# A change to a kernel

A Trainium2 kernel in raw Bass. Each change is traced through the code before it is run; then its result is given, and at the end why.

## The inputs

From the reference program:

~~~python
D_MODEL = 1024
BATCH = 1
SEQ = 512
DEPTH = 2
N_A_LAYERS = DEPTH // 2
N_B_LAYERS = DEPTH - N_A_LAYERS
CONV_WIDTH = 3
N_HEADS = 16
HEAD_DIM = D_MODEL // N_HEADS
N_KV_HEADS = 4
GQA_GROUP = N_HEADS // N_KV_HEADS
CMP_BLOCK = 32
CMP_STRIDE = 16
CMP_HIDDEN = 4 * HEAD_DIM
SEL_BLOCK = 64
SEL_TOP = 16
WINDOW = 512
Q_BLOCK = 128
N_EXPERTS = 16
N_GROUPS = 4
EXPERTS_PER_GROUP = N_EXPERTS // N_GROUPS
TOP_K = 2
D_FF_EXPERT = D_MODEL // 2
ALPHA = (2 * DEPTH) ** 0.25
BETA = (8 * DEPTH) ** -0.25
LN_EPS = 1e-5
NEG = -1e30
FORCE = 1e9
kernel_name = "hybrid_shortconv_nsa_yoco_moe"
_drawn_inputs = setup_inputs
def setup_inputs(seed: int = 0) -> dict:
    key = jax.random.key(seed)
    ks = jax.random.split(key, 24)
    f32 = jnp.float32
    D = D_MODEL
    nrm = lambda k, shape, s: jax.random.normal(k, shape, f32) * s
    gate_pattern = jnp.repeat(jnp.array([0.0, 0.0, 1.0, 0.0, 0.0, 1.0], f32), D)
    return {
        "x": nrm(ks[0], (BATCH, SEQ, D), 1.0),
        "c": nrm(ks[1], (BATCH, D), 1.0),
        "ada_w": nrm(ks[2], (DEPTH, D, 6 * D), 0.1 * D ** -0.5),
        "ada_b": gate_pattern[None, :] + nrm(ks[3], (DEPTH, 6 * D), 0.02),
        "ln_g": 1.0 + nrm(ks[4], (DEPTH, 2, D), 0.02),
        "ln_b": nrm(ks[5], (DEPTH, 2, D), 0.02),
        "conv_w_in": nrm(ks[6], (N_A_LAYERS, D, 3 * D), D ** -0.5),
        "conv_w": nrm(ks[7], (N_A_LAYERS, CONV_WIDTH, D), CONV_WIDTH ** -0.5),
        "conv_b": nrm(ks[8], (N_A_LAYERS, D), 0.02),
        "conv_w_out": nrm(ks[9], (N_A_LAYERS, D, D), BETA * D ** -0.5),
        "w_kv": nrm(ks[10], (D, 6 * N_KV_HEADS * HEAD_DIM), D ** -0.5),
        "cmp_pe": nrm(ks[11], (2, CMP_BLOCK, HEAD_DIM), 0.02),
        "cmp_w1": nrm(ks[12], (2, CMP_BLOCK * HEAD_DIM, CMP_HIDDEN), (CMP_BLOCK * HEAD_DIM) ** -0.5),
        "cmp_b1": nrm(ks[13], (2, CMP_HIDDEN), 0.02),
        "cmp_w2": nrm(ks[14], (2, CMP_HIDDEN, HEAD_DIM), CMP_HIDDEN ** -0.5),
        "cmp_b2": nrm(ks[15], (2, HEAD_DIM), 0.02),
        "w_qg": nrm(ks[16], (N_B_LAYERS, D, N_HEADS * HEAD_DIM + 3 * N_HEADS), D ** -0.5),
        "b_g": nrm(ks[17], (N_B_LAYERS, 3 * N_HEADS), 0.02),
        "w_o": nrm(ks[18], (N_B_LAYERS, N_HEADS * HEAD_DIM, D), BETA * (N_HEADS * HEAD_DIM) ** -0.5),
        "router_w": nrm(ks[19], (D, N_EXPERTS), D ** -0.5),
        "router_bias": nrm(ks[20], (N_EXPERTS,), 0.01),
        "w_gu": nrm(ks[21], (DEPTH, N_EXPERTS, D, 2 * D_FF_EXPERT), D ** -0.5),
        "w_down": nrm(ks[22], (DEPTH, N_EXPERTS, D_FF_EXPERT, D), BETA * D_FF_EXPERT ** -0.5),
    }
def setup_inputs(seed=0):
    import zlib
    import numpy as np
    out = dict(_drawn_inputs(seed))
    spreads = {}
    factors = {'cmp_pe': 13.681, 'cmp_b1': 5.288, 'cmp_b2': 4.704, 'b_g': 26.675}
    for name, (base, spread) in spreads.items():
        noise = np.random.default_rng([zlib.crc32(name.encode()), seed]).standard_normal(out[name].shape)
        drawn = base * np.exp(spread * noise) if base else spread * noise
        out[name] = __import__('jax').numpy.asarray(drawn.astype(out[name].dtype))
    for name, factor in factors.items():
        out[name] = (out[name] * factor).astype(out[name].dtype)
    return out
~~~

## The kernel

This version passes the check below. Parts that the changes do not touch are left out, as marked.

~~~python
from contextlib import ExitStack
import concourse.bass as bass
from concourse import mybir
F32 = mybir.dt.float32
F32R = mybir.dt.float32r
BF16 = mybir.dt.bfloat16
U32 = mybir.dt.uint32
ALU = mybir.AluOpType
ACT = mybir.ActivationFunctionType
AX_X = mybir.AxisListType.X
P = 128
BANK = 512
D = 1024
SEQ = 512
DEPTH = 2
KD = D // P
TT = SEQ // P
NH, HD, NKV = 16, 64, 4
GQA = NH // NKV
NCMP, CMP_STRIDE, CMP_BLOCK = 31, 16, 32
NE, NG, EPG, FF = 16, 4, 4, 512
# ... lines 22 to 25 left out
NRAW = 6
NSPLIT = 3
NADA = 4
CAP = 128
# ... lines 30 to 43 stand in the diff
            for i in range(2) for kh in range(2)]
    qw = [w_qg[0].rearrange("(k p) n -> p k n", p=P)[:, :, g * 2 * P:(g + 1) * 2 * P] for g in range(NKV)]
    ow = [cols4(w_o[0], kh, n * BANK) for n in range(2) for kh in range(2)]
    B_CONV = 0
    B_COUT = B_CONV + len(conv_in)
# ... lines 49 to 58 left out
    with ExitStack() as ctx:
# ... lines 60 to 64 left out
        def at(name, shape, dt, offset):
            return nc.alloc_sbuf_tensor_at(name, shape, dt, offset=offset)
# ... lines 67 to 73 left out
        class Count:
            pool = {}
            def __init__(self, name, total=0):
                if name not in Count.pool:
                    Count.pool[name] = [sem(name), 0]
                self.sem, self.base = Count.pool[name]
                Count.pool[name][1] += total
            def at(self, value):
                return self.sem, self.base + value
# ... lines 83 to 87 left out
        KB = 1024
        X0 = region(16416)
        U0 = region(32 * KB)
        V0 = region(32 * KB)
        S0 = region(40 * KB + 128)
        A0 = region(12 * KB)
        rows = at("rows", [P, 3, D], F32, A0)
        ident = new("ident", [P, P], F32)
        identb = new("identb", [P, P], BF16)
        ones_col = new("ones_col", [P, 1], F32)
# ... lines 98 to 100 left out
        small = new("small", [P, P], F32)
        silu_c = new("silu_c", [P, KD], F32)
# ... lines 103 to 110 left out
        acol = new("acol", [P, KD], F32)
        bcol = new("bcol", [P, KD], F32)
        rbias = new("rbias", [P, NE], F32)
        xt = at("xt", [P, TT, D], F32, X0)
        z = at("z", [P, 4, SEQ + 2], F32, X0)
        ct = at("ct", [P, 4, SEQ], F32, X0 + 4 * (SEQ + 2) * 4)
        u_hi = at("u_hi", [P, KD, SEQ], F32R, U0)
        u_lo = at("u_lo", [P, KD, SEQ], F32R, U0 + 16 * KB)
        u_t = at("u_t", [P, KD, SEQ], F32, U0 + 16 * KB)
        v_hi = at("v_hi", [P, KD, SEQ], F32R, V0)
        v_lo = at("v_lo", [P, KD, SEQ], F32R, V0 + 16 * KB)
        ada = at("ada", [P, NADA, D], F32, S0)
        acc = at("acc", [P, 2, D], F32, S0 + 16 * KB)
        bias0 = at("bias0", [P, D], F32, S0 + 24 * KB)
        modrow = at("modrow", [P, D], F32, S0 + 28 * KB)
# ... lines 126 to 135 stand in the diff
        hi_done, lo_done, blk_used = sem("hi_done"), sem("lo_done"), sem("blk_used")
        x_in = sem("x_in")
        small_clear, small_in, small_t, small_ready = (sem("small_clear"), sem("small_in"),
                                                       sem("small_t"), sem("small_ready"))
        silu_ready = sem("silu_ready")
        const_step, const_v = sem("const_step"), sem("const_v")
# ... lines 142 to 146 left out
        stored = sem("stored")
# ... lines 148 to 156 stand in the diff
        def row_slot(key):
            return ROW_SLOT[key[0], key[2]]
        def row_count(key):
            return sum(row_slot(k) == row_slot(key) for k in row_plan[:R[key]])
        def row(key):
            return rows[:, row_slot(key), :]
        def wait_row(eng, key):
            eng.wait_ge(row_in[row_slot(key)], 16 * (row_count(key) + 1))
        def row_free(eng, *keys):
            for key in keys:
                eng.sem_inc(row_used[row_slot(key)], 1)
        def load_block(sp, b, src):
            if b >= NRAW:
                sp.wait_ge(blk_used, b - NRAW + 1)
            sp.dma_start(shape_block(raw[:, b % NRAW, :], src), src).then_inc(raw_in[b % NRAW], 16)
        def split_hi(act, b):
            act.wait_ge(raw_in[b % NRAW], 16 * (b // NRAW + 1))
            if b >= NSPLIT:
                act.wait_ge(blk_used, b - NSPLIT + 1)
            nc.scalar.activation(w_hi[:, b % NSPLIT, :], raw[:, b % NRAW, :], ACT.Copy).then_inc(hi_done, 1)
        def split_lo(dve, b):
            dve.wait_ge(hi_done, b + 1)
            s = b % NRAW
            nc.vector.tensor_tensor(w_lo[:, s, :], raw[:, s, :], w_hi[:, b % NSPLIT, :].bitcast(F32),
                                    ALU.subtract).then_inc(lo_done, 1)
        def mm3(o, lh, ll, rh, rl, start, stop):
            nc.tensor.matmul(o, lh, rl, start=start, stop=False)
            nc.tensor.matmul(o, ll, rh, start=False, stop=False)
            return nc.tensor.matmul(o, lh, rh, start=False, stop=stop)
# ... lines 186 to 190 left out
        def small_loads(eng):
            eng.wait_ge(small_clear, 1)
            half_swap = cmp_pe.rearrange("i (a h) d -> (i a) h d", h=2)
            for dst, src in (
                    (small_rows[C_CW:C_CW + 24, :], conv_w[0].rearrange("w (k p) -> (w k) p", p=P)),
# ... lines 196 to 207 stand in the diff
            pool.wait_ge(const_step, 2)
            nc.gpsimd.affine_select(out=ident[:], in_=ident[:], compare_op=ALU.not_equal, fill=1.0, base=0,
                                    pattern=[[-1, P]], channel_multiplier=1).then_inc(const_step, 1)
# ... lines 211 to 224 left out
        class AdaPass:
            def __init__(self, j0, j1, ring, accs, bias, row_, n_ring, n_acc):
                self.j0, self.j1, self.ring, self.accs, self.bias, self.row = j0, j1, ring, accs, bias, row_
                self.n_ring, self.n_acc = n_ring, n_acc
                n = j1 - j0
                self.loaded = [Count(f"ada{j0}_in{i}", 16 * n * KD // n_ring) for i in range(n_ring)]
                self.cleared = Count("ada_cleared", n if bias is None else 1)
# ... lines 232 to 238 stand in the diff
            n = j - s.j0
# ... lines 240 to 252 left out
        def mod_store(pool, s, j):
            pool.wait_ge(*s.row_made.at(2 * (j - s.j0 + 1)))
            row_ap = s.row[0:1, (j - s.j0) % s.n_acc, :] if s.bias is None else s.row[0:1, :]
            pool.dma_start(scratch["mods"][j:j + 1, :], row_ap).then_inc(s.stored.sem, 16)
        def mod_stored(pool, j):
            s = ada_a if j < ada_a.j1 else ada_b2
            pool.wait_ge(*s.stored.at(16 * (j - s.j0 + 1 if j < ada_a.j1 else 4)))
# ... lines 260 to 274 left out
        def ada_macs(dve, s, t0, n):
            for t in range(t0, min(t0 + n, (s.j1 - s.j0) * KD)):
# ... lines 277 to 280 left out
                if k == 0:
# ... lines 282 to 287 stand in the diff
                nc.vector.scalar_tensor_tensor(out=a, in0=s.ring[:, t % s.n_ring, :], scalar=silu_c[:, k:k + 1],
                                               in1=a if k or s.bias is None else s.bias[:], op0=ALU.mult,
                                               op1=ALU.add).then_inc(s.mac.sem, 1)
        def mod_sums(pe, s, j, banks):
            n = j - s.j0
            pe.wait_ge(*s.mac.at((n + 1) * KD))
            if n >= 1:
                pe.wait_ge(*s.row_made.at(2 * n))
            for h in range(2):
                m = nc.tensor.matmul(banks[h][0:1, :], ones_col[:, 0:1],
                                     s.accs[:, n % s.n_acc, h * BANK:(h + 1) * BANK], start=True, stop=True)
            m.then_inc(s.summed.sem, 1)
        def mod_rows(act, s, j, banks):
            n = j - s.j0
            act.wait_ge(*s.summed.at(n + 1))
            if n >= 1:
                act.wait_ge(*s.stored.at(16 * n))
            dst = s.row[0:1, n % s.n_acc, :] if s.bias is None else s.row[0:1, :]
            for h in range(2):
                nc.scalar.activation(dst[:, h * BANK:(h + 1) * BANK], banks[h][0:1, :],
                                     ACT.Copy).then_inc(s.row_made.sem, 1)
        class Turn:
            def __init__(self, ready=None, banks=(4, 5, 6, 7), split=True):
                self.banks = banks
                self.ready = ready or Count("turn_ready", TT)
                self.turned = Count("turn_turned", 2 * TT)
                self.hi, self.lo = Count("turn_hi", 2 * TT), Count("turn_lo", 2 * TT * split)
        def turn_pe(pe, s, src, i):
            pe.wait_ge(*s.ready.at(i + 1))
            for h in range(2):
                n = 2 * i + h
                if n >= 4:
                    pe.wait_ge(*s.lo.at(n - 3))
                for q in range(4):
                    t = nc.tensor.transpose(bank[s.banks[n % 4]][:, q * P:(q + 1) * P],
                                            src[:, (4 * h + q) * P:(4 * h + q + 1) * P], ident[:])
                t.then_inc(s.turned.sem, 1)
        def turn_act(act, s, dst_hi, i):
            for h in range(2):
                n = 2 * i + h
                act.wait_ge(*s.turned.at(n + 1))
                nc.scalar.activation(dst_hi[:, 4 * h:4 * h + 4, i * P:(i + 1) * P],
                                     bank[s.banks[n % 4]][:].rearrange("p (k t) -> p k t", k=4),
                                     ACT.Copy).then_inc(s.hi.sem, 1)
# ... lines 332 to 370 left out
        def turn_dve(dve, s, dst_hi, dst_lo, i):
            for h in range(2):
                n = 2 * i + h
                dve.wait_ge(*s.hi.at(n + 1))
                part = (slice(None), slice(4 * h, 4 * h + 4), slice(i * P, (i + 1) * P))
                nc.vector.tensor_tensor(dst_lo[part], bank[s.banks[n % 4]][:].rearrange("p (k t) -> p k t", k=4),
                                        dst_hi[part].bitcast(F32), ALU.subtract).then_inc(s.lo.sem, 1)
# ... lines 378 to 384 left out
            m = nc.vector.scalar_tensor_tensor(out=u, in0=row(("mod", l, sc)), scalar=1.0, in1=xt[:, i, :],
                                               op0=ALU.add, op1=ALU.mult)
            link(dve, dve_n, dve_step, m)
            m = nc.vector.tensor_tensor(u, u, row(("mod", l, sh)), ALU.add).then_inc(s.ready.sem, 1)
# ... lines 389 to 430 left out
        def norm_last_dve(dve, s, i):
# ... lines 432 to 441 left out
            nc.vector.scalar_tensor_tensor(out=xt[:, i, :], in0=xt[:, i, :], scalar=ln_mv[:, i, 3:4],
# ... lines 443 to 455 stand in the diff
                    pe.wait_ge(lo_done, b + 1)
                    if kh == 0:
                        free(n)
                    wh = w_hi[:, b % NSPLIT, :].rearrange("p (k n) -> p k n", k=4)
# ... lines 460 to 462 left out
                    for i in range(TT):
                        if n == 1 and kh == 0 and i == TT - 1:
                            pe.wait_ge(*moes[0].pre.at(1))
                        for kk in range(4):
                            k = 4 * kh + kk
                            t = slice(i * P, (i + 1) * P)
                            m = mm3(bank[s.banks[4 * n + i]][:], v_hi[:, k, t], v_lo[:, k, t], wh[:, kk, :], wl[:, kk, :],
# ... lines 470 to 475 stand in the diff
                wait_row(dve, ln.gate)
            if i < TT - 1:
                dve.wait_ge(*s.mm.at((TT - 1) * n + i + 1))
# ... lines 479 to 486 left out
                                           op0=ALU.mult, op1=ALU.add).then_inc(s.res.sem, 1)
# ... lines 488 to 529 stand in the diff
                        for m in range(4):
                            conv_product(act, g, m)
# ... lines 532 to 539 stand in the diff
                            act.wait_ge(conv_z, q + 1)
                            nc.scalar.activation(ct[:, m, :], z[:, m, 2:2 + SEQ], ACT.Identity,
                                                 bias=small[:, C_CB + q:C_CB + q + 1],
                                                 scale=small[:, C_CW + 16 + q:C_CW + 17 + q]).then_inc(conv_t, 1)
                    if part == 2:
                        for m in range(4):
                            q = 4 * half + m
# ... lines 547 to 567 stand in the diff
                        conv_product(dve, g, m)
# ... lines 569 to 575 stand in the diff
                            q = 4 * half + m
# ... lines 577 to 585 left out
                if kh == 1 and part == 2:
                    for m in range(4):
                        q = 4 * half + m
# ... lines 589 to 594 stand in the diff
            split_hi(act, b0 + 2 + NSPLIT)
# ... lines 596 to 602 left out
        def front_dve(dve, s, proj, b0, times):
            l, ln = s.l, s.ln0
            split_lo(dve, b0 + NSPLIT)
            dve.wait_ge(*s.logit.at(1))
# ... lines 607 to 613 stand in the diff
            link(dve, dve_n, dve_step, nc.vector.scalar_tensor_tensor(out=bcol[:], in0=sc, scalar=1.0, in1=b,
                                                                      op0=ALU.add, op1=ALU.mult))
            nc.vector.tensor_tensor(bcol[:], bcol[:], sh, ALU.add).then_inc(s.pre.sem, 1)
            nc.vector.tensor_tensor(rws[:], rw[:], bc(acol[:], [P, KD, NE], 2), ALU.mult).then_inc(s.pre.sem, 1)
            dve.wait_ge(*s.pre.at(2))
# ... lines 619 to 633 stand in the diff
            for i in range(TT):
                proj_residual(dve, proj, ln, 0, i)
            split_lo(dve, b0 + 2 + NSPLIT)
            for i in range(TT):
# ... lines 638 to 642 left out
                if i == TT - 1:
# ... lines 644 to 656 stand in the diff
                                     scratch["mods"][mod_order.index((l, SH2)), :], ln_g[l, 0], ln_b[l, 0],
                                     ln_g[l, 1], ln_b[l, 1])):
# ... lines 659 to 665 stand in the diff
                pool.wait_ge(*s.pre.at(5))
# ... lines 667 to 692 left out
        def rnew(name, shape, dt=F32):
# ... lines 694 to 696 left out
            here = rat[0]
# ... lines 698 to 707 stand in the diff
        oh1 = rnew("oh1", [P, TT, NE])
# ... lines 709 to 724 left out
        class Moe:
# ... lines 726 to 732 stand in the diff
                self.listed, self.logit = Count("moe_listed", 3), Count("moe_logit", 2)
# ... lines 734 to 746 left out
        moes = [Moe(l) for l in range(DEPTH)]
        def bc(ap, shape, axis):
            return ap.unsqueeze(axis).to_broadcast(shape)
        def router_pe(pe, s, proj, i):
# ... lines 751 to 757 left out
            for k in range(KD):
                if k % 4 == 0:
                    pe.wait_ge(*s.turn.hi.at(2 * i + k // 4 + 1))
                m = nc.tensor.matmul(o, u_t[:, k, t], rws[:, k, :], start=False, stop=(k == KD - 1))
# ... lines 762 to 768 stand in the diff
# ... lines 769 to 774 left out
        def route_dve(dve, s):
            def go(ins):
                link(dve, dve_n, dve_step, ins)
            V = nc.vector
            full, grp = [P, TT, NE], [P, TT, NG]
            dve.wait_ge(*s.logit.at(2))
            lg = bank[s.proj_banks[4]][:, 0:TT * NE].rearrange("p (i e) -> p i e", e=NE)
            go(V.tensor_reduce(col[:, 0, :], lg, AX_X, ALU.max))
            V.tensor_tensor(aff[:], lg, bc(col[:, 0, :], full, 2), ALU.subtract).then_inc(s.exp_in.sem, 1)
# ... lines 784 to 917 left out
        def step_load(sp, s, pair, p, first=0, last=False):
# ... lines 919 to 948 left out
        def expert_pe(pe, s, pair, p, last=False):
# ... lines 950 to 983 left out
        def expert_act(act, s, pair, p, last=False):
# ... lines 985 to 1013 left out
        def expert_dve(dve, s, pair, p, last=False):
# ... lines 1015 to 1297 left out
        HC = 2
# ... lines 1299 to 1539 left out
        SCALE = HD ** -0.5
# ... lines 1541 to 1970 left out
        def att_pool(pool):
# ... lines 1972 to 1987 left out
            pool.dma_start(vb2[:], cmp_b2[1].partition_broadcast(P)).then_inc(att_in, 16)
            pool.dma_start(bg[:], b_g[0].partition_broadcast(P)).then_inc(att_in, 16)
            pool.wait_ge(fl_made, 2)
# ... lines 1991 to 1996 stand in the diff
# ... lines 1997 to 2013 left out
            sp.wait_ge(*ada_b2.stored.at(16 * 4))
            for i in range(TT):
                sp.dma_start(xt[:, i, :], scratch["x"][i * P:(i + 1) * P, :]).then_inc(x_back, 16)
# ... lines 2017 to 2027 stand in the diff
                sp.dma_start(scratch[f"y{l}"][(NE - 1) * CAP:NE * CAP, :], x[0, 0:CAP, :]).then_inc(stored, 16)
# ... lines 2029 to 2034 left out
            for i in range(TT):
                sp.wait_ge(*norms[1, 1].done.at(i + 1))
                sp.dma_start(out[0, i * P:(i + 1) * P, :], xt[:, i, :]).then_inc(stored, 16)
            sp.wait_ge(stored, 16 * (TT + DEPTH))
# ... lines 2039 to 2068 stand in the diff
            att_act(act)
            moe_act(act, moes[1])
        @block.vector
        def _(dve):
            nc.vector.memset(small_rows[:], 0.0).then_inc(small_clear, 1)
# ... lines 2074 to 2092 stand in the diff
            front_dve(dve, moes[0], cout, B_COUT, 1)
            moe_dve(dve, moes[0])
            att_dve(dve)
# ... lines 2096 to 2112 stand in the diff
            moe_pe(pe, moes[1], wo)
# ... lines 2114 to 2126 left out
    scratch = {name: nc.dram_tensor(f"scratch_{name}", shape, F32, kind="Internal").ap() for name, shape in
               (("mods", (6 * DEPTH, D)), ("u0", (SEQ, D)), ("u1", (SEQ, D)),
                ("y0", (NE * CAP, D)), ("y1", (NE * CAP, D)), ("x", (SEQ, D)))}
# ... lines 2130 to 2132 left out
~~~

## The check

Each version is built for the chip and then run in the instruction-level simulator with its race detector on. The run must end, and the outputs must be finite and agree with the reference within bounds. A version can fail by a data race, a semaphore race, a deadlock, NaN or inf, wrong values, a read of memory that it has not written, or a refusal by the build. The simulator fills memory that was never written with NaN and refuses most reads of bytes that still belong to an earlier tile.

## Change 1, to the kernel above

~~~diff
--- before.py
+++ after.py
@@ -30,14 +30,14 @@
 LIMIT = CAP
 EBLK = 6
 SH1, SC1, G1, SH2, SC2, G2 = range(6)
-C_CW, C_CB, C_B1, C_B2, C_C, C_PE, C_PES = 0, 24, 32, 36, 37, 45, 77
+C_CW, C_CB, C_B1, C_B2, C_PE, C_PES, C_AB = 0, 24, 32, 36, 45, 77, 109
 def hybrid_trunk(nc, x, c, ada_w, ada_b, ln_g, ln_b, conv_w_in, conv_w, conv_b, conv_w_out,
                  w_kv, cmp_pe, cmp_w1, cmp_b1, cmp_w2, cmp_b2, w_qg, b_g, w_o,
                  router_w, router_bias, w_gu, w_down, out, scratch):
     def cols4(w, kh, c0):
         return w.rearrange("(k p) n -> p k n", p=P)[:, 4 * kh:4 * kh + 4, c0:c0 + BANK]
-    conv_in = [cols4(conv_w_in[0], kh, part * D + half * BANK)
-               for half in range(2) for part in (1, 2, 0) for kh in range(2)]
+    conv_order = [(0, 0), (1, 0), (0, 1), (1, 1)] + [(g, kh) for g in range(2, 6) for kh in range(2)]
+    conv_in = [cols4(conv_w_in[0], kh, (1, 2, 0)[g % 3] * D + g // 3 * BANK) for g, kh in conv_order]
     conv_out = [cols4(conv_w_out[0], kh, n * BANK) for n in range(2) for kh in range(2)]
     kv = [cols4(w_kv, kh, g * BANK) for g in range(3) for kh in range(2)]
     cmp1 = [cmp_w1[i].rearrange("(k p) n -> p k n", p=P)[:, 8 * kh:8 * kh + 8, :]
@@ -126,10 +126,12 @@
         ada2 = at("ada2", [P, NADA, D], F32, w_lo_at)
         acc2 = at("acc2", [P, 4, D], F32, X0)
         us = at("us", [P, 2, D], F32, S0 + 32 * KB)
-        arow = at("arow", [P, D], F32, S0)
-        brow = at("brow", [P, D], F32, S0 + 4 * KB)
-        mod_r = at("mod_r", [6 * KD, P], F32, S0 + 21 * KB)
-        ytmp = at("ytmp", [P, 2, BANK], F32, S0 + 17 * KB)
+        arow = at("arow", [P, D], F32, U0)
+        brow = at("brow", [P, D], F32, U0 + 4 * KB)
+        ytmp = at("ytmp", [P, 2, BANK], F32, U0 + 8 * KB)
+        mod_r = at("mod_r", [6 * KD, P], F32, U0 + 12 * KB)
+        mod_w = at("mod_w", [P, 4, 4, BANK], F32, V0)
+        c_rows = at("c_rows", [KD, P], F32, S0 + 28 * KB)
         small_rows = at("small_rows", [P, P], F32, U0)
         bank = [ctx.enter_context(nc.psum_tensor(f"bank{i}", [P, BANK], F32)) for i in range(8)]
         raw_in = [sem(f"raw_in{i}") for i in range(NRAW)]
@@ -148,9 +150,9 @@
         x_full = sem("x_full")
         row_plan = []
         for l in range(DEPTH):
-            row_plan += [("mod", l, SC1), ("mod", l, SH1), ("mod", l, SC2), ("g", l, 0), ("b", l, 0), ("mod", l, G1),
-                         ("mod", l, G2), ("g", l, 1), ("b", l, 1)]
-        ROW_SLOT = {("mod", SC1): 1, ("mod", SH1): 2, ("mod", SC2): 0, ("g", 0): 1, ("b", 0): 2, ("mod", G1): 0,
+            row_plan += [("mod", l, SC1), ("mod", l, SH1)] if l else []
+            row_plan += [("mod", l, G1), ("g", l, 0), ("b", l, 0), ("mod", l, G2), ("g", l, 1), ("b", l, 1)]
+        ROW_SLOT = {("mod", SC1): 1, ("mod", SH1): 2, ("g", 0): 1, ("b", 0): 2, ("mod", G1): 0,
                     ("mod", G2): 0, ("g", 1): 1, ("b", 1): 2}
         mod_order = [(l, v) for l in range(DEPTH) for v in (SC1, SH1, G1, SC2, SH2, G2)]
         R = {k: i for i, k in enumerate(row_plan)}
@@ -196,12 +198,14 @@
                     (small_rows[C_CB:C_CB + 8, :], conv_b[0].rearrange("(k p) -> k p", p=P)),
                     (small_rows[C_B1:C_B1 + 4, :], cmp_b1.rearrange("i (h p) -> (i h) p", p=P)),
                     (small_rows[C_B2:C_B2 + 1, 0:HD], cmp_b2[0:1, :]),
-                    (small_rows[C_C:C_C + KD, :], c[0].rearrange("(k p) -> k p", p=P)),
+                    (small_rows[C_AB:C_AB + KD, :], ada_b[0, SC1 * D:(SC1 + 1) * D].rearrange("(k p) -> k p", p=P)),
+                    (small_rows[C_AB + KD:C_AB + 2 * KD, :],
+                     ada_b[0, SH1 * D:(SH1 + 1) * D].rearrange("(k p) -> k p", p=P)),
                     (small_rows[C_PE:C_PE + 32, :], cmp_pe.rearrange("i (a h) d -> (i a) (h d)", h=2)),
                     (small_rows[C_PES:C_PES + 32, 0:HD], half_swap[:, 1, :]),
                     (small_rows[C_PES:C_PES + 32, HD:P], half_swap[:, 0, :])):
                 eng.dma_start(dst, src).then_inc(small_in, 16)
-        N_SMALL = 8
+        N_SMALL = 9
         def constants(pool):
             nc.gpsimd.memset(ident[:], 0.0).then_inc(const_step, 1)
             nc.gpsimd.memset(ones_b[:], 1.0).then_inc(const_step, 1)
@@ -232,7 +236,86 @@
                 self.bias_in, self.mac = Count(f"ada{j0}_bias_in", 16 * n), Count("ada_mac", n * KD)
                 self.summed, self.row_made, self.stored = (Count("mod_sum", n), Count("mod_row", 2 * n),
                                                            Count("mod_stored", 16 * n))
-        ada_a = AdaPass(0, 8, ada, acc, bias0, modrow, NADA, 2)
+        c_in = Count("moe_y_out0", 16)
+        x_in2 = Count("moe_u_out0", 16)
+        pro_in = [Count(f"ada8_in{i}", 32) for i in range(4)]
+        pro_mac, pro_cols, pro_col_made = Count("ada_mac", 4 * KD), Count("mod_sum", 4), Count("mod_row", 4)
+        pro_turned, pro_act, pro_lo = Count("turn_turned", KD), Count("turn_hi", 20), Count("turn_lo", KD)
+        PRO_BANK = (3, 7)
+        def pro_load(sp, n):
+            h, v, part = n // 4, (SC1, SH1)[n // 2 % 2], n % 2
+            if n >= 4:
+                sp.wait_ge(*pro_mac.at(4 * (n - 3)))
+            sp.dma_start(mod_w[:, n % 4, :, :],
+                         ada_w[0, 4 * part * P:4 * (part + 1) * P, v * D + h * BANK:v * D + (h + 1) * BANK]
+                         .rearrange("(k p) n -> p k n", p=P)).then_inc(pro_in[n % 4].sem, 16)
+        def pro_macs(dve, n):
+            h, v, part = n // 4, n // 2 % 2, n % 2
+            a = acc[:, v, h * BANK:(h + 1) * BANK]
+            dve.wait_ge(*pro_in[n % 4].at(16 * (n // 4 + 1)))
+            for kk in range(4):
+                k = 4 * part + kk
+                if k == 0:
+                    m = nc.vector.tensor_scalar(a, mod_w[:, n % 4, kk, :], silu_c[:, 0:1], None, ALU.mult)
+                else:
+                    dve.wait_ge(*pro_mac.at(4 * n + kk))
+                    m = nc.vector.scalar_tensor_tensor(out=a, in0=mod_w[:, n % 4, kk, :], scalar=silu_c[:, k:k + 1],
+                                                       in1=a, op0=ALU.mult, op1=ALU.add)
+                m.then_inc(pro_mac.sem, 1)
+        def pro_cols_pe(pe, h, v):
+            pe.wait_ge(*pro_mac.at(16 * h + 8 * v + 8))
+            for q in range(4):
+                m = nc.tensor.matmul(bank[PRO_BANK[h]][:, 4 * v + q:4 * v + q + 1],
+                                     acc[:, v, (4 * h + q) * P:(4 * h + q + 1) * P], ones_col[:, 0:1], start=True,
+                                     stop=True)
+            m.then_inc(pro_cols.sem, 1)
+        def pro_cols_dve(dve, h, v):
+            dve.wait_ge(*pro_cols.at(2 * h + v + 1))
+            o, ks = bank[PRO_BANK[h]][:, 4 * v:4 * v + 4], slice(4 * h, 4 * h + 4)
+            b = small[:, C_AB + KD * v + 4 * h:C_AB + KD * v + 4 * h + 4]
+            if v == 0:
+                m = nc.vector.scalar_tensor_tensor(out=acol[:, ks], in0=o, scalar=1.0, in1=b, op0=ALU.add, op1=ALU.add)
+            else:
+                m = nc.vector.tensor_tensor(bcol[:, ks], o, b, ALU.add)
+            m.then_inc(pro_col_made.sem, 1)
+        def pro_turn_pe(pe, h):
+            if h == 0:
+                pe.wait_ge(x_in, 16)
+            else:
+                pe.wait_ge(*x_in2.at(16))
+                pe.wait_ge(*pro_act.at(4))
+            for k in range(4 * h, 4 * h + 4):
+                for i in range(TT):
+                    t = nc.tensor.transpose(bank[4 + k % 4][:, i * P:(i + 1) * P], xt[:, i, k * P:(k + 1) * P], ident[:])
+                t.then_inc(pro_turned.sem, 1)
+        def pro_copy_act(act):
+            for k in range(4, KD):
+                act.wait_ge(*pro_turned.at(k + 1))
+                nc.scalar.activation(u_t[:, k, :], bank[4 + k % 4][:], ACT.Copy).then_inc(pro_act.sem, 1)
+        def pro_scale_act(act, h):
+            act.wait_ge(*pro_col_made.at(2 * h + 1))
+            for k in range(4 * h, 4 * h + 4):
+                if h == 0:
+                    act.wait_ge(*pro_turned.at(k + 1))
+                    src = bank[4 + k % 4][:]
+                else:
+                    act.wait_ge(*pro_act.at(8 + k - 3))
+                    src = u_t[:, k, :]
+                nc.scalar.activation(u_t[:, k, :], src, ACT.Copy, scale=acol[:, k:k + 1]).then_inc(pro_act.sem, 1)
+        def pro_hi_act(act, h):
+            act.wait_ge(*pro_col_made.at(2 * h + 2))
+            for k in range(4 * h, 4 * h + 4):
+                act.wait_ge(*pro_act.at(12 * h + k % 4 + 1))
+                nc.scalar.activation(u_hi[:, k, :], u_t[:, k, :], ACT.Identity, bias=bcol[:, k:k + 1]
+                                     ).then_inc(pro_act.sem, 1)
+        def pro_lo_dve(dve, h):
+            dve.wait_ge(*pro_col_made.at(2 * h + 2))
+            for k in range(4 * h, 4 * h + 4):
+                dve.wait_ge(*pro_act.at(12 * h + 4 + k % 4 + 1))
+                nc.vector.scalar_tensor_tensor(out=u_lo[:, k, :], in0=u_t[:, k, :], scalar=bcol[:, k:k + 1],
+                                               in1=u_hi[:, k, :].bitcast(F32), op0=ALU.add, op1=ALU.subtract
+                                               ).then_inc(pro_lo.sem, 1)
+        ada_a = AdaPass(2, 8, ada, acc, bias0, modrow, NADA, 2)
         ada_b2 = AdaPass(8, 12, ada2, acc2, None, acc2, NADA, 4)
         def ada_loads(pool, s, j):
             l, v = mod_order[j]
@@ -282,6 +365,8 @@
                     dve.wait_ge(*s.bias_in.at(16 * (j + 1)))
                     if s.bias is not None and j >= s.n_acc:
                         dve.wait_ge(*s.summed.at(j - s.n_acc + 1))
+                    if s.bias is not None and j == 0:
+                        dve.wait_ge(*pro_cols.at(4))
                 if t:
                     dve.wait_ge(*s.mac.at(t))
                 a = s.accs[:, j % s.n_acc, :]
@@ -443,13 +528,13 @@
                                            in1=row(("b", s.l, s.w)), op0=ALU.mult, op1=ALU.add).then_inc(s.done.sem, 1)
         norms = {(l, w): Norm(l, w) for l in range(DEPTH) for w in range(2)}
         turn_u, turn_moe0, turn_x, turn_q, turn_moe1 = (
-            Turn(), Turn(norms[0, 0].norm, (0, 1, 2, 3), False), Turn(norms[0, 1].norm), Turn(None, (2, 3, 6, 7)),
+            None, Turn(norms[0, 0].norm, (0, 1, 2, 3), False), Turn(norms[0, 1].norm), Turn(None, (2, 3, 6, 7)),
             Turn(norms[1, 0].norm, (0, 1, 2, 7), False))
         class Proj:
             def __init__(self, tag, b0, banks):
                 self.banks = banks
                 self.b0, self.mm, self.res = b0, Count("proj_mm", 2 * (TT - 1)), Count("proj_gated", 2 * TT)
-        def proj_pe(pe, s, b0, free):
+        def proj_pe(pe, s, b0, free, between):
             for n in range(2):
                 for kh in range(2):
                     b = b0 + 2 * n + kh
@@ -470,6 +555,8 @@
                                     start=(k == 0), stop=(k == KD - 1))
                         if kh == 1 and i < TT - 1:
                             m.then_inc(s.mm.sem, 1)
+                        if n == 0 and kh == 1 and i == 1:
+                            between()
                     m.then_inc(blk_used, 1)
         def proj_residual(dve, s, ln, n, i):
             if n == 0 and i == 0:
@@ -488,42 +575,59 @@
         conv_c, conv_z, conv_t, conv_v, conv_hi, conv_lo = (sem("conv_" + n) for n in ("c", "z", "t", "v", "hi", "lo"))
         cout = Proj("cout", B_COUT, range(8))
         N_CIN = len(conv_in)
-        MACS_FIRST, MACS_SLOT = 16, 4
+        MACS = (0, 0, 6, 4, 4, 4, 6, 6, 6, 2, 2, 2)
+        SUM_AT = {5: 2, 6: 3, 8: 4, 9: 5}
+        def conv_bank(g, m):
+            return bank[4 + m if g == 1 else m]
         def conv_product(eng, g, m):
             if m < 3:
                 eng.wait_ge(conv_mm, 3 * g + m + 1)
             else:
-                eng.wait_ge(blk_used, 2 * g + 2)
+                eng.wait_ge(blk_used, conv_order.index((g, 1)) + 1)
         def conv_pe(pe):
             for b in range(N_CIN):
-                g, kh = b // 2, b % 2
-                if b >= 3 and b % 2 == 1:
-                    mod_sums(pe, ada_a, (b + 1) // 2, bank[4:6])
+                g, kh = conv_order[b]
+                if b in SUM_AT:
+                    if b == 5:
+                        pe.wait_ge(conv_z, 4)
+                    mod_sums(pe, ada_a, SUM_AT[b], bank[4:6])
                 pe.wait_ge(lo_done, b + 1)
                 wh = w_hi[:, b % NSPLIT, :].rearrange("p (k n) -> p k n", k=4)
                 wl = w_lo[:, b % NRAW, :].rearrange("p (k n) -> p k n", k=4)
                 for m in range(4):
-                    if kh == 0 and g >= 1:
-                        pe.wait_ge((conv_c, conv_z, conv_v)[(g - 1) % 3], 4 * ((g - 1) // 3) + m + 1)
+                    if kh == 0 and g >= 2:
+                        last = 0 if g == 2 else g - 1
+                        pe.wait_ge((conv_c, conv_z, conv_v)[last % 3], 4 * (last // 3) + m + 1)
+                    if g == 1 and kh == 0:
+                        pe.wait_ge(*pro_act.at(8 + m + 1))
+                        if m == 3:
+                            pe.wait_ge(*pro_col_made.at(4))
                     for kk in range(4):
                         k = 4 * kh + kk
+                        if b in (0, 2) and m == 0:
+                            pe.wait_ge(*pro_lo.at(k + 1))
                         c_ = slice(m * P, (m + 1) * P)
-                        mm = mm3(bank[m][:], wh[:, kk, c_], wl[:, kk, c_], u_hi[:, k, :], u_lo[:, k, :],
+                        mm = mm3(conv_bank(g, m)[:], wh[:, kk, c_], wl[:, kk, c_], u_hi[:, k, :], u_lo[:, k, :],
                                  start=(k == 0), stop=(k == KD - 1))
                     if kh == 1 and m < 3:
                         mm.then_inc(conv_mm, 1)
+                    if b == 0 and m == 1:
+                        pro_turn_pe(pe, 1)
+                    if b == 1 and m == 1:
+                        pro_cols_pe(pe, 1, 0)
+                        pro_cols_pe(pe, 1, 1)
                 mm.then_inc(blk_used, 1)
-            mod_sums(pe, ada_a, 7, bank[4:6])
             def free(n):
                 if n == 0:
                     pe.wait_ge(conv_v, 2 * 4)
                     pe.wait_ge(conv_lo, 2 * 4)
                 else:
-                    pe.wait_ge(*ada_a.row_made.at(16))
-            proj_pe(pe, cout, B_COUT, free)
+                    pe.wait_ge(*ada_a.row_made.at(12))
+            mod_sums(pe, ada_a, 6, bank[4:6])
+            proj_pe(pe, cout, B_COUT, free, lambda: mod_sums(pe, ada_a, 7, bank[4:6]))
         def conv_act(act):
             for b in range(N_CIN):
-                g, kh = b // 2, b % 2
+                g, kh = conv_order[b]
                 half, part = g // 3, g % 3
                 if kh == 1:
                     if part == 0:
@@ -532,8 +636,8 @@
                             if half:
                                 act.wait_ge(conv_lo, m + 1)
                             else:
-                                act.wait_ge(*turn_u.turned.at(2 * TT))
-                            nc.scalar.activation(ct[:, m, :], bank[m][:], ACT.Copy).then_inc(conv_c, 1)
+                                act.wait_ge(*pro_turned.at(KD))
+                            nc.scalar.activation(ct[:, m, :], conv_bank(g, m)[:], ACT.Copy).then_inc(conv_c, 1)
                     if part == 1:
                         for m in range(4):
                             q = 4 * half + m
@@ -547,21 +651,23 @@
                             act.wait_ge(conv_v, q + 1)
                             nc.scalar.activation(v_hi[:, q, :], ct[:, m, :], ACT.Copy).then_inc(conv_hi, 1)
                 split_hi(act, b + NSPLIT)
-                if b >= 3 and b % 2 == 1:
-                    mod_rows(act, ada_a, (b + 1) // 2, bank[4:6])
-                    mod_store(act, ada_a, (b + 1) // 2)
-            mod_rows(act, ada_a, 7, bank[4:6])
-            mod_store(act, ada_a, 7)
+                if b in SUM_AT:
+                    mod_rows(act, ada_a, SUM_AT[b], bank[4:6])
+                    mod_store(act, ada_a, SUM_AT[b])
+            for j in (6, 7):
+                mod_rows(act, ada_a, j, bank[4:6])
+                mod_store(act, ada_a, j)
         def conv_dve(dve):
             for b in range(N_CIN):
-                g, kh = b // 2, b % 2
+                g, kh = conv_order[b]
                 half, part = g // 3, g % 3
+                ada_macs(dve, ada_a, sum(MACS[:b]), MACS[b])
                 if kh == 1 and part == 1:
                     for m in range(4):
                         q = 4 * half + m
                         conv_product(dve, g, m)
                         dve.wait_ge(conv_c, q + 1)
-                        nc.vector.tensor_tensor(z[:, m, 2:2 + SEQ], ct[:, m, :], bank[m][:], ALU.mult
+                        nc.vector.tensor_tensor(z[:, m, 2:2 + SEQ], ct[:, m, :], conv_bank(g, m)[:], ALU.mult
                                                 ).then_inc(conv_z, 1)
                 if kh == 1 and part == 2:
                     for m in range(4):
@@ -569,7 +675,6 @@
                         nc.vector.tensor_tensor(ct[:, m, :], ct[:, m, :], bank[m][:], ALU.mult
                                                 ).then_inc(conv_v, 1)
                 split_lo(dve, b + NSPLIT)
-                ada_macs(dve, ada_a, MACS_FIRST + MACS_SLOT * b, MACS_SLOT)
                 if kh == 1 and part == 1:
                     for tap in (1, 0):
                         for m in range(4):
@@ -589,6 +694,7 @@
                         dve.wait_ge(conv_hi, q + 1)
                         nc.vector.tensor_tensor(v_lo[:, q, :], ct[:, m, :], v_hi[:, q, :].bitcast(F32),
                                                 ALU.subtract).then_inc(conv_lo, 1)
+            ada_macs(dve, ada_a, sum(MACS), 6 * KD - sum(MACS))
         def front_act(act, s, b0):
             for b in range(b0, b0 + 2):
                 split_hi(act, b + NSPLIT)
@@ -607,7 +713,7 @@
             nc.vector.tensor_copy(mod_cols[:].rearrange("p i k -> p (i k)"), bank[s.proj_banks[7]][:, 0:6 * KD]
                                   ).then_inc(s.pre.sem, 1)
             dve.wait_ge(*s.pre.at(1))
-            dve.wait_ge(*s.pre_in.at(16 * 9))
+            dve.wait_ge(*s.pre_in.at(16 * 10))
             sc, sh, g, b = (mod_cols[:, i, :] for i in range(4))
             link(dve, dve_n, dve_step, nc.vector.scalar_tensor_tensor(out=acol[:], in0=sc, scalar=1.0, in1=g,
                                                                       op0=ALU.add, op1=ALU.mult))
@@ -619,15 +725,13 @@
             link(dve, dve_n, dve_step, nc.vector.tensor_tensor(rwb[:], rw[:], bc(bcol[:], [P, KD, NE], 2), ALU.mult))
             nc.vector.tensor_reduce(rwb_sum[:], rwb[:].rearrange("p k e -> p e k"), AX_X, ALU.add
                                     ).then_inc(s.rwb_made.sem, 1)
-            wait_row(dve, ("mod", l, SC2))
             wait_row(dve, ("g", l, 0))
             wait_row(dve, ("b", l, 0))
-            nc.vector.scalar_tensor_tensor(out=arow[:], in0=row(("mod", l, SC2)), scalar=1.0, in1=row(("g", l, 0)),
+            nc.vector.scalar_tensor_tensor(out=arow[:], in0=us[:, 1, :], scalar=1.0, in1=row(("g", l, 0)),
                                            op0=ALU.add, op1=ALU.mult).then_inc(s.pre.sem, 1)
             link(dve, dve_n, dve_step, nc.vector.scalar_tensor_tensor(
-                out=us[:, 0, :], in0=row(("mod", l, SC2)), scalar=1.0, in1=row(("b", l, 0)), op0=ALU.add, op1=ALU.mult))
+                out=us[:, 0, :], in0=us[:, 1, :], scalar=1.0, in1=row(("b", l, 0)), op0=ALU.add, op1=ALU.mult))
             dve.wait_ge(*s.pre.at(4))
-            row_free(dve, ("mod", l, SC2))
             nc.vector.tensor_tensor(brow[:], us[:, 0, :], brow[:], ALU.add).then_inc(s.pre.sem, 1)
             dve.wait_ge(x_back, 16 * TT * times)
             split_lo(dve, b0 + 1 + NSPLIT)
@@ -644,13 +748,17 @@
                     row_free(dve, ln.gate)
             norm_coef(dve, ln, TT - 1)
             split_lo(dve, b0 + 3 + NSPLIT)
+        def front_rows_pool(pool, s):
+            l = s.l
+            row_load(pool, ("mod", l, G1))
+            row_load(pool, ("g", l, 0))
+            row_load(pool, ("b", l, 0))
+            mod_stored(pool, mod_order.index((l, SC2)))
+            pool.dma_start(us[:, 1, :], scratch["mods"][mod_order.index((l, SC2)), :].partition_broadcast(P)
+                           ).then_inc(s.pre_in.sem, 16)
         def front_pool(pool, s):
             l = s.l
-            for v in (SC2, SH2):
-                mod_stored(pool, mod_order.index((l, v)))
-            row_load(pool, ("mod", l, SC2))
-            row_load(pool, ("g", l, 0))
-            row_load(pool, ("b", l, 0))
+            mod_stored(pool, mod_order.index((l, SH2)))
             pool.dma_start(brow[:], scratch["mods"][mod_order.index((l, SH2)), :].partition_broadcast(P)
                            ).then_inc(s.pre_in.sem, 16)
             for i, src in enumerate((scratch["mods"][mod_order.index((l, SC2)), :],
@@ -659,7 +767,6 @@
                 pool.dma_start(mod_r[KD * i:KD * (i + 1), :], src.rearrange("(k p) -> k p", p=P)).then_inc(s.pre_in.sem, 16)
             pool.dma_start(rw[:], router_w.rearrange("(k p) n -> p k n", p=P)).then_inc(s.pre_in.sem, 16)
             pool.dma_start(rbias[:], router_bias.partition_broadcast(P)).then_inc(s.pre_in.sem, 16)
-            row_load(pool, ("mod", l, G1))
             for i in range(TT):
                 u = us[:, i % 2, :]
                 pool.wait_ge(*s.ln0.norm.at(i + 1))
@@ -698,10 +805,10 @@
             rat[0] += (n * (2 if dt == BF16 else 4) + 31) // 32 * 32
             assert rat[0] <= S0 + 30 * KB
             return at(name, shape, dt, here)
-        rw = at("rw", [P, KD, NE], F32, S0 + 30 * KB)
-        rws = at("rws", [P, KD, NE], F32, S0 + 30 * KB + 512)
-        rwb = at("rwb", [P, KD, NE], F32, S0 + 30 * KB + 1024)
-        rwb_sum = at("rwb_sum", [P, NE], F32, S0 + 30 * KB + 1536)
+        rw = at("rw", [P, KD, NE], F32, U0 + 13 * KB)
+        rws = at("rws", [P, KD, NE], F32, U0 + 13 * KB + 512)
+        rwb = at("rwb", [P, KD, NE], F32, U0 + 13 * KB + 1024)
+        rwb_sum = at("rwb_sum", [P, NE], F32, U0 + 13 * KB + 1536)
         aff = rnew("aff", [P, TT, NE])
         bia = rnew("bia", [P, TT, NE])
         tmp = rnew("tmp", [P, TT, NE])
@@ -726,7 +833,7 @@
             def __init__(self, l):
                 self.l, self.b0, self.ln, self.ln0 = l, B_MOE[l], norms[l, 1], norms[l, 0]
                 self.proj_banks = ((0, 1, 2, 3, 4, 5, 6, 7), (0, 1, 2, 7, 3, 4, 5, 6))[l]
-                self.pre_in, self.pre, self.u_made = Count("moe_pre_in", 16 * 9), Count("moe_pre", 5), Count("moe_u_made", 2 * TT)
+                self.pre_in, self.pre, self.u_made = Count("moe_pre_in", 16 * 10), Count("moe_pre", 5), Count("moe_u_made", 2 * TT)
                 self.u, self.y = scratch[f"u{l}"], scratch[f"y{l}"]
                 once = {n: Count("moe_" + n, 1) for n in ("rwb_made", "exp_in", "expd", "chose", "posd")}
                 self.rwb_made, self.exp_in, self.expd, self.chose, self.posd = once.values()
@@ -762,7 +869,7 @@
             if i == TT - 1:
                 m.then_inc(s.logit.sem, 1)
         def cols_pe(pe, s):
-            pe.wait_ge(*s.pre_in.at(16 * 9))
+            pe.wait_ge(*s.pre_in.at(16 * 10))
             nc.tensor.transpose(bank[s.proj_banks[7]][:, 0:6 * KD], mod_r[:], ident[0:6 * KD, 0:6 * KD]
                                 ).then_inc(s.logit.sem, 1)
         def front_pe(pe, s, proj):
@@ -1991,6 +2098,7 @@
             pool.dma_start(wg[:], w_qg[0].rearrange("(k p) n -> p k n", p=P)[:, :, D:D + 3 * NH]).then_inc(wg_in, 16)
             attention_pool(pool)
             pool.wait_ge(att_v, 5 * KD)
+            front_rows_pool(pool, moes[1])
             front_pool(pool, moes[1])
         def att_sp(sp):
             load_block(sp, B_KVG[1] + 1, kv[3])
@@ -2017,11 +2125,20 @@
         block = ctx.enter_context(nc.Block())
         @block.sync
         def _(sp):
-            for i in range(TT):
-                sp.dma_start(xt[:, i, :], x[0, i * P:(i + 1) * P, :]).then_inc(x_in, 16)
-            sp.wait_ge(*ada_a.mac.at(12))
+            x_tiles = x[0].rearrange("(i p) d -> p i d", p=P)
+            pro_load(sp, 0)
+            pro_load(sp, 1)
+            sp.dma_start(xt[:, :, 0:BANK], x_tiles[:, :, 0:BANK]).then_inc(x_in, 16)
+            pro_load(sp, 2)
+            pro_load(sp, 3)
+            load_block(sp, 0, conv_in[0])
+            sp.dma_start(xt[:, :, BANK:D], x_tiles[:, :, BANK:D]).then_inc(x_in2.sem, 16)
+            load_block(sp, 1, conv_in[1])
+            for n in range(4, 8):
+                pro_load(sp, n)
             for b, src in enumerate(conv_in):
-                load_block(sp, b, src)
+                if b >= 2:
+                    load_block(sp, b, src)
             for b in range(4):
                 load_block(sp, B_COUT + b, conv_out[b])
             for l in range(DEPTH):
@@ -2039,30 +2156,30 @@
         @block.gpsimd
         def _(pool):
             constants(pool)
-            ada_loads(pool, ada_a, 0)
-            ada_loads(pool, ada_a, 1)
-            row_load(pool, ("mod", 0, SC1))
-            row_load(pool, ("mod", 0, SH1))
-            for j in range(2, 8):
+            pool.wait_ge(*pro_mac.at(28))
+            for j in range(2, 7):
                 ada_loads(pool, ada_a, j)
-            pool.wait_ge(*ada_a.stored.at(16 * 8))
+            front_rows_pool(pool, moes[0])
+            ada_loads(pool, ada_a, 7)
+            pool.wait_ge(blk_used, N_CIN)
             front_pool(pool, moes[0])
             moe_pool(pool, moes[0])
             att_pool(pool)
             moe_pool(pool, moes[1])
         @block.scalar
         def _(act):
+            act.dma_start(c_rows[:], c[0].rearrange("(k p) -> k p", p=P)).then_inc(c_in.sem, 16)
             small_loads(act)
-            act.wait_ge(small_ready, 1)
-            nc.scalar.activation(silu_c[:], small[:, C_C:C_C + KD], ACT.Silu).then_inc(silu_ready, 1)
-            mod_rows(act, ada_a, 0, bank[4:6])
-            mod_store(act, ada_a, 0)
-            mod_rows(act, ada_a, 1, bank[4:6])
-            mod_store(act, ada_a, 1)
-            for b in range(NSPLIT):
-                split_hi(act, b)
-            for i in range(TT):
-                turn_act(act, turn_u, u_hi, i)
+            act.wait_ge(small_t, 1)
+            nc.scalar.activation(silu_c[:], bank[0][:, 0:KD], ACT.Silu).then_inc(silu_ready, 1)
+            pro_scale_act(act, 0)
+            split_hi(act, 0)
+            pro_hi_act(act, 0)
+            split_hi(act, 1)
+            pro_copy_act(act)
+            split_hi(act, 2)
+            pro_scale_act(act, 1)
+            pro_hi_act(act, 1)
             conv_act(act)
             front_act(act, moes[0], B_COUT)
             moe_act(act, moes[0])
@@ -2074,19 +2191,28 @@
             nc.vector.memset(bias0[:], 0.0).then_inc(ada_a.cleared.sem, 1)
             nc.vector.memset(ones_col[:], 1.0).then_inc(const_v, 1)
             nc.vector.memset(eps_col[:], LN_EPS).then_inc(const_v, 1)
-            dve.wait_ge(small_t, 1)
-            nc.vector.tensor_copy(small[:], bank[0][:, 0:P]).then_inc(small_ready, 1)
             dve.wait_ge(silu_ready, 1)
-            ada_macs(dve, ada_a, 0, MACS_FIRST)
-            for b in range(NSPLIT):
-                split_lo(dve, b)
-            dve.wait_ge(x_in, 16 * TT)
-            for i in range(TT + 1):
-                if i < TT:
-                    modulate(dve, turn_u, 0, SC1, SH1, i)
-                if i >= 1:
-                    turn_dve(dve, turn_u, u_hi, u_lo, i - 1)
-            dve.wait_ge(*turn_u.turned.at(2 * TT))
+            pro_macs(dve, 0)
+            pro_macs(dve, 1)
+            dve.wait_ge(small_t, 2)
+            nc.vector.tensor_copy(small[:], bank[1][:, 0:P]).then_inc(small_ready, 1)
+            dve.wait_ge(small_ready, 1)
+            pro_cols_dve(dve, 0, 0)
+            pro_macs(dve, 2)
+            pro_macs(dve, 3)
+            pro_cols_dve(dve, 0, 1)
+            split_lo(dve, 0)
+            pro_lo_dve(dve, 0)
+            for n in range(4, 6):
+                pro_macs(dve, n)
+            split_lo(dve, 1)
+            for n in range(6, 8):
+                pro_macs(dve, n)
+            split_lo(dve, 2)
+            pro_cols_dve(dve, 1, 0)
+            pro_cols_dve(dve, 1, 1)
+            pro_lo_dve(dve, 1)
+            dve.wait_ge(*pro_turned.at(KD))
             nc.vector.memset(z[:, :, 0:2], 0.0).then_inc(const_v, 1)
             dve.wait_ge(const_v, 3)
             conv_dve(dve)
@@ -2096,17 +2222,18 @@
             moe_dve(dve, moes[1])
         @block.tensor
         def _(pe):
+            pe.wait_ge(const_step, 3)
+            pe.wait_ge(*c_in.at(16))
+            nc.tensor.transpose(bank[0][:, 0:KD], c_rows[:], ident[0:KD, 0:KD]).then_inc(small_t, 1)
             pe.wait_ge(const_step, N_CONST)
             pe.wait_ge(small_in, 16 * N_SMALL)
-            nc.tensor.transpose(bank[0][:, 0:P], small_rows[:], ident[:]).then_inc(small_t, 1)
+            nc.tensor.transpose(bank[1][:, 0:P], small_rows[:], ident[:]).then_inc(small_t, 1)
             pe.wait_ge(const_v, 2)
-            mod_sums(pe, ada_a, 0, bank[4:6])
-            mod_sums(pe, ada_a, 1, bank[4:6])
-            pe.wait_ge(*ada_a.row_made.at(4))
-            for i in range(TT):
-                turn_pe(pe, turn_u, us[:, i % 2, :], i)
+            pro_turn_pe(pe, 0)
+            pro_cols_pe(pe, 0, 0)
+            pro_cols_pe(pe, 0, 1)
             pe.wait_ge(small_ready, 1)
-            pe.wait_ge(*turn_u.lo.at(2 * TT))
+            pe.wait_ge(*pro_col_made.at(2))
             conv_pe(pe)
             moe_pe(pe, moes[0], cout)
             att_pe(pe)
~~~

### Trace

1. Hunks in the diff's order.
- Constants: `C_C` goes, `C_AB` = 109 arrives. `conv_order` becomes (0,0), (1,0), (0,1), (1,1), then groups 2 to 5.
- Buffers: `arow`, `brow`, `ytmp`, `mod_r` move to U0. `mod_w` (32 KiB) sits at V0, `c_rows` at S0+28K.
- Row plan: SC2 leaves, and layer 0 loses SC1 and SH1.
- `small_loads`: the c load becomes two bias loads, `N_SMALL` 9.
- A new prologue (`pro_*`) uses shared Counts, banks 3 and 4 to 7, `acc`, `acol`, `bcol`, `u_t`, `u_hi`, `u_lo`. `ada_a` becomes rows 2 to 7.
- `ada_macs` gains a wait on `pro_cols`.
- `proj_pe` gains `between`.
- conv functions: group 1 in banks 4 to 7, new `MACS` and `SUM_AT`.
- front functions: SC2 row through `us[:, 1, :]`, `pre_in` 16*10, `rw` family at U0+13K.
- Engine blocks: `sync`, `gpsimd`, `scalar`, `vector`, `tensor` reordered around the prologue.

2. Small rows: `C_AB` rows 109..116 and 117..124 lie inside 128. `C_PES` ends at 108. The loads number CW, CB, B1, B2, two AB, PE and two PES = 9, equal to `N_SMALL`. `C_C` has no printed reader left, since silu now reads `bank[0][:, 0:KD]`.

3. Counts. `pro_macs` runs n = 0..7 with 4 increments each: 32 = `4 * KD`. `pro_cols` gets one per (h, v): 4. `pro_col_made` gets 4. `pro_turned` gets 8. `pro_act` gets scale 4, hi 4, copy 4, scale 4, hi 4 = 20. `pro_lo` gets 8. `pro_in[i]` gets two DMAs each, 32. All totals match, so later users of the shared names start from the right bases.

4. The values of `pro_act` on ACT are: scale(0) 1..4, hi(0) 5..8, copy 9..12, scale(1) 13..16, hi(1) 17..20. `pro_scale_act(1)` at k=4 waits `8 + k - 3` = 9, at k=7 waits 12. `pro_hi_act(1)` waits 13..16. `pro_lo_dve` waits 5..8 for h=0 and 17..20 for h=1. Each names the exact producer, and the in-place `u_lo` over `u_t` is written after the hi read.

5. `mod_w` slots: load n=4 waits `pro_mac` 4, n=7 waits 16. These are the last mac of slots 0 and 3. Closed. `acc` reuse by `ada_a` j=0 waits `pro_cols.at(4)`; j=1 follows on the same engine. `c_rows` shares bytes with `modrow`; the latter's first write follows sums that depend on silu, which depends on the transpose of `c_rows`.

6. Could the new order of PE, ACT and DVE deadlock? PE b=0 needs `lo_done` 1 and `pro_lo` 1..4, from DVE before n=4. After m=1, `pro_turn_pe(pe, 1)` needs `pro_act` 4 and the second x DMA. ACT copies then pass. PE b=1 needs `lo_done` 2, which DVE gives after macs 4 and 5. m=3 waits `pro_col_made` 4; DVE needs `split_lo(2)`, fed by `split_hi(2)` after the copies, and `pro_cols` 4, issued by PE after m=1. No cycle.

7. `MACS` against `SUM_AT`: sums at b=5, 6, 8, 9 need 8, 16, 24, 32 macs. Cumulative macs before `split_lo` of the same trip are 18 through b=5, 30 through b=7 and 36 through b=8. Mac t=16 (j=2) waits `summed` 1, which PE makes at b=5; t=24 waits 2, made at b=6; t=32 waits 3, made at b=8; t=40, in b=11, waits 4, made at b=9. The last trip completes, and the remaining macs are `6 * KD - 46` = 2.

8. Banks 0 to 3. Bank 0 is read by silu, on which every mac rests. Bank 1 is read before `small_ready`, which PE waits on. Bank 3 is `PRO_BANK[0]`, and PE waits `pro_col_made.at(2)` before `conv_pe`. Closed by those waits.

9. Banks 4 to 7, first half: `pro_turn_pe(pe, 0)` fills them, `pro_scale_act(act, 0)` reads them, and the second turn waits `pro_act` 4, the fourth read. Closed.

10. Banks 4 to 7, second half: `pro_turn_pe(pe, 1)` writes `bank[4 + k % 4]`, so k=7 fills bank 7. Its reader is `nc.scalar.activation(u_t[:, k, :], bank[4 + k % 4][:], ACT.Copy)`, the increment to `pro_act` 12. Who writes bank 7 next? `PRO_BANK = (3, 7)`, so `pro_cols_pe(pe, 1, 0)` writes bank 7 columns 0..3 and `(1, 1)` columns 4..7. Both are issued at `if b == 1 and m == 1`.

11. Waits PE has passed by then: b=1 is (1, 0), so m=0 waits `pro_act.at(9)` and m=1 waits `pro_act.at(10)`. These cover the copies of k=4 and k=5, banks 4 and 5. The wait for bank 7, `pro_act.at(12)`, comes only at m=3, after the column matmuls. `pro_cols_pe` itself waits only `pro_mac.at(24)` or `pro_mac.at(32)`.

12. Does a `pro_mac` or `lo_done` value imply the k=7 copy? Macs 4 and 5 follow `pro_lo_dve(dve, 0)`, which needs `pro_act` 8. Macs 6 and 7 follow `split_lo(dve, 1)`, which needs `hi_done` 2, and ACT issues `split_hi(act, 1)` before `pro_copy_act`. The SP loads behind these macs wait on `pro_mac` alone. `split_lo(2)`, which would reflect the copies through `split_hi(2)`, comes after macs 6 and 7. So no chain includes `pro_act` 11 or 12.

13. The unordered pair is therefore the ACT copy of the whole of bank 7 against the PE matmuls with `start=True` into its columns 0..7. The Trainium skill's PSUM page says two engines on one bank and quadrant at once collide even at different addresses; here the addresses overlap too. In usual timing twelve matmuls at m=1 may give ACT the time to finish, so values may come out right, but nothing orders it.

14. Other moves, briefly. The sum at b=5 into banks 4 and 5 waits `conv_z` 4, the last reads of group 1. The `ct` writes over `xt` wait `pro_turned` 8. `front_pool` waits `blk_used` `N_CIN` before writing into U0, by when `u_hi` is consumed. The insides of `row_load` and `ada_loads` are left out.

15. Counts, slots and wait cycles close. The one fault found is bank 7 between `pro_copy_act` at k=7 and `pro_cols_pe(pe, 1, 0)`, missing an order on every schedule. A race detector that follows semaphores should report it before any value is compared; values would probably stay right if it did not.

Verdict before the run: it fails with a data race (chance of passing: 12 in 100).

### Result

The version failed with a data race.

~~~text
PsumBankConflict: PSUM bank conflict (core 0): PE WRITE(bank7) and the earlier Activation READ(bank7) both use PSUM bank 7, partitions 0-31, and nothing orders them: the earlier instruction is Activation instruction #25 and engine PE is only synchronized with Activation instructions through #23.
Prior Instruction I-1540 : ACT Activation wait:S[turn_turned]>=8 out=[dt.float32@u_t_77_set+3584:[[4096, 128], [1, 512]]] in=[dt.float32@bank7_set:[[512, 128], [1, 512]], 0, 1, 0] func=ActivationFunctionType.Copy  update:S[turn_hi]++1
Current Instruction I-5734 :  PE Matmult wait:S[ada_mac]>=24 out=[dt.float32@bank7_set:[[512, 128], [1, 1]]] in=[dt.float32@ones_col_55_set:[[1, 128], [1, 1]], dt.float32@acc_81_set+512:[[2048, 128], [1, 128]]] start_tensor_calc=True stop_tensor_calc=True tile_size=(128, 128) tile_position=(0, 0) 
~~~

## Trying a fix

Steps 10 to 13 found it: Activation #25 is the k=7 copy (`turn_hi` 12), and the matmul waits only `ada_mac` 24. PE needs `pro_act` 12. Bank 7 also lacks an order between DVE's `(1, 0)` read and PE's `(1, 1)` write; waiting for `pro_cols` 4 supplies it.

~~~diff
--- before.py
+++ after.py
@@ -265,4 +265,6 @@
         def pro_cols_pe(pe, h, v):
             pe.wait_ge(*pro_mac.at(16 * h + 8 * v + 8))
+            if h == 1:
+                pe.wait_ge(*pro_act.at(12))
             for q in range(4):
                 m = nc.tensor.matmul(bank[PRO_BANK[h]][:, 4 * v + q:4 * v + q + 1],
@@ -271,5 +273,5 @@
             m.then_inc(pro_cols.sem, 1)
         def pro_cols_dve(dve, h, v):
-            dve.wait_ge(*pro_cols.at(2 * h + v + 1))
+            dve.wait_ge(*pro_cols.at(4 if h else v + 1))
             o, ks = bank[PRO_BANK[h]][:, 4 * v:4 * v + 4], slice(4 * h, 4 * h + 4)
             b = small[:, C_AB + KD * v + 4 * h:C_AB + KD * v + 4 * h + 4]
~~~

The copy at k=7 now precedes both column sums in bank 7, and both sums precede either DVE read. ACT's copies need only `pro_turned`, issued in block 0, and all 32 macs precede the DVE reads, so no wait cycle appears. No total changes. In the first half, DVE reads columns 0..3 before the macs that release the second sum. The remaining risk is a hidden fault in the moved buffers or left-out lines. Chance of passing: 77 in 100.

The patched version failed with a data race.

~~~text
RaceCondition: Single-core race (core 0)
WRITE(oneh_130) without proper synchronization with prior op READ(modrow_83) that updates mod_stored to 96, but this WRITE only waited on mod_stored >= 80. The prior op is SDMA packets on HWDGE queue of Activation (qActDynamicHW) engines 0 (#15 on engine 0).
Prior Instruction I-1687 : ACT DMACopy wait:S[mod_row]>=16 out=[dt.float32@scratch_mods_set+7168:[[1024, 1], [1, 1024]]] in=[dt.float32@modrow_83_set:[[1024, 1], [1, 1024]]] queue=qActDynamicHW mode=Copy oob_is_err=True cce_op=AluOpType.bypass single_packet=False ant_dge_precooked=True  update:S[mod_stored]+=16
Current Instruction I-3825 : DVE TensorTensor out=[dt.bfloat16@oneh_130_set+512:[[1024, 128], [1, 512]]] in=[dt.float32@slots_63_set:[[128, 128], [0, 4], [1, 128]], dt.float32@posm_129_set+4:[[64, 128], [1, 4], [0, 128]]] op=AluOpType.is_equal  update:S[moe_oh_made]++1
~~~

### A second try, on top of the first

The bank 7 conflict is gone, and a second fault that it hid shows. ACT's DMA I-1687 reads `modrow` for mods row 7 (offset 7168) and takes `mod_stored` to 96. DVE's I-3825 writes `oneh`, which shares those bytes, knowing only 80: that is the fifth store, waited for by `mod_rows(act, ada_a, 7, ...)`. The old kernel had `pool.wait_ge(*ada_a.stored.at(16 * 8))` before `front_pool`. The change put `pool.wait_ge(blk_used, N_CIN)` there, and nothing counts the last of six stores. A repair must order layer 0's MoE writes behind 96. Pool is a risky place, because the row 7 sum now runs inside `proj_pe`, where `cols_pe`, which needs `front_pool`, is likely also called. DVE, ahead of `front_dve`, depends on neither and precedes the whole routing.

~~~diff
--- before.py
+++ after.py
@@ -2219,4 +2219,5 @@
             dve.wait_ge(const_v, 3)
             conv_dve(dve)
+            dve.wait_ge(*ada_a.stored.at(16 * 6))
             front_dve(dve, moes[0], cout, B_COUT, 1)
             moe_dve(dve, moes[0])
~~~

`conv_dve` has by then issued all 48 macs and splits through block 14, so PE can reach the row 7 sum in block 13, and ACT stores the row before `front_act`: no wait cycle. Stores of `ada_b2` count above 96 and rest on later DVE macs, so the shared count stays ordered. Routing writes should follow DVE. The residual risk is another reuse that the removed Pool wait used to cover, or a fault in layer 1's left-out lines. Chance of passing: 77 in 100.

The patched version passed the check.

The passing run confirms the three waits together; none was tested alone, and the patched version was not run on a chip. They cure both faults, with more order than needed: all of `front_dve` follows the row 7 store. The start of `route_dve` was another place. "Nothing counts the last of six stores" holds only before `oneh`: later `ada_b2.stored.at(16 * 4)` passes it. "Depends on neither" is false: the wait needs the row 7 sum. Where `cols_pe` is called was a guess. That the stores of `ada_b2` rest on later DVE macs, and that the routing writes follow DVE, also rest on lines left out.

## Why change 1 failed

The deciding rule is in the message and in the Trainium skill's PSUM page: two engines on one bank and quadrant need an order. Before the change, `pe.wait_ge(*turn_u.lo.at(2 * TT))` put the reads of the turned banks before the convolution on PE. A chip could be harmed too. The page has an overlapping ACT read returning wrong data with an error, and here the columns also overlap. How often the two would overlap was not measured.

The second fault falls under another rule: a compute engine may write bytes that a DMA reads only behind something that shows the read is over, usually that DMA's full completion count. Each increment of 16 tells of its own transfer, so the count for the fifth store says nothing of the sixth. The Pool wait for all stores, ahead of `front_pool`, had carried that order to the MoE work of layer 0. `blk_used` counts matmul blocks, and PE reaches `N_CIN` before it issues the row 7 sum, so that wait cannot cover the row 7 store.

The trace in hindsight. Steps 10 to 13 decided the first fault: waits 9 and 10 passed, 12 needed.

Step 7 is false: "the remaining macs are `6 * KD - 46` = 2". `MACS` sums to 42, so 6 remain; no wait changes.

The trace missed a second unordered pair on bank 7, between `pro_cols_dve(dve, 1, 0)` and `pro_cols_pe(pe, 1, 1)`. The patched version waits for `pro_cols.at(4 if h else v + 1)`. That pair alone was not run.

It also missed the `modrow` race. Step 5 looks at the first write of `modrow` and not at its last read. Step 14 checks the new `blk_used` wait for U0 only and not for what the removed `ada_a.stored` wait had covered, so step 15 closes too early.

The result settles step 12's doubt about a chain through `pro_mac`: there is none to #25.

To carry over. When a new matmul reuses a PSUM bank that another engine is still copying out, compare the semaphore value PE has passed at that program point with the increment of that bank's last reader. Then make the same check for the engine that reads the new result while the next write to the bank is issued. When a change replaces a wait, list every buffer whose reuse the old wait ordered, the source of the last DMA included, and find what orders each one now.
